# A change to a kernel

A Trainium2 kernel in raw Bass. Each change is traced through the code before it is run; then its result is given, and at the end why.

## The inputs

From the reference program:

~~~python
D_MODEL = 1024
BATCH = 1
SEQ = 256
DEPTH = 2
A_HEAD_DIM = 64
A_HEADS = D_MODEL // A_HEAD_DIM
DILATED_PAIRS = ((128, 1), (512, 4), (2048, 16))
DBLK = 128
MLA_HEADS = D_MODEL // 64
Q_RANK = 3 * D_MODEL // 8
KV_RANK = D_MODEL // 4
NOPE_DIM = 64
ROPE_DIM = 32
QK_DIM = NOPE_DIM + ROPE_DIM
V_DIM = 64
QBLK = 128
ROPE_THETA = 10000.0
N_EXPERTS = 64
N_GROUPS = 8
TOPK_GROUPS = 4
TOP_K = 6
EXPERT_DIM = D_MODEL // 4
SHARED_DIM = D_MODEL // 4
ROUTED_SCALE = 2.5
EXPERT_BLOCK = 256
NORM_EPS = 1e-6
kernel_name = 'yoco_dilated_mla_moe_adaln_block'
_drawn_inputs = setup_inputs
def setup_inputs(seed: int = 0) -> dict:
    key = jax.random.key(seed)
    ks = jax.random.split(key, 40)
    ctr = [0]
    def nxt():
        ctr[0] += 1
        return ks[ctr[0] - 1]
    f32 = jnp.float32
    D = D_MODEL
    n_a, n_b = _layer_split()
    def w(shape, fan_in, scale=1.0):
        return jax.random.normal(nxt(), shape, f32) * (scale * fan_in ** -0.5)
    def gain(shape):
        return 1.0 + 0.05 * jax.random.normal(nxt(), shape, f32)
    def small(shape, s):
        return s * jax.random.normal(nxt(), shape, f32)
    x = jax.random.normal(nxt(), (BATCH, SEQ, D), f32)
    c = jax.random.normal(nxt(), (BATCH, D), f32)
    pos = (jnp.arange(SEQ, dtype=jnp.int32)[None, :]
           + jax.random.randint(nxt(), (BATCH, 1), 0, 64, dtype=jnp.int32))
    return {
        'x': x, 'c': c, 'pos': pos,
        'ada_w': w((DEPTH, D, 6 * D), D, 0.5),
        'ada_b': small((DEPTH, 6 * D), 0.05),
        'norm1_g': gain((DEPTH, D)),
        'norm2_g': gain((DEPTH, D)),
        'a_w_qkv': w((n_a, D, 3 * A_HEADS * A_HEAD_DIM), D),
        'a_q_norm': gain((n_a, A_HEAD_DIM)),
        'a_k_norm': gain((n_a, A_HEAD_DIM)),
        'a_w_o': w((n_a, A_HEADS * A_HEAD_DIM, D), A_HEADS * A_HEAD_DIM),
        'kv_ada_w': w((D, 2 * D), D, 0.5),
        'kv_ada_b': small((2 * D,), 0.05),
        'kv_norm_g': gain((D,)),
        'kv_w_down': w((D, KV_RANK + ROPE_DIM), D),
        'kv_latent_norm': gain((KV_RANK,)),
        'kv_w_uk': w((KV_RANK, MLA_HEADS * NOPE_DIM), KV_RANK),
        'kv_w_uv': w((KV_RANK, MLA_HEADS * V_DIM), KV_RANK),
        'kv_k_norm': gain((QK_DIM,)),
        'b_w_dq': w((n_b, D, Q_RANK), D),
        'b_q_latent_norm': gain((n_b, Q_RANK)),
        'b_w_uq': w((n_b, Q_RANK, MLA_HEADS * QK_DIM), Q_RANK),
        'b_q_norm': gain((n_b, QK_DIM)),
        'b_w_o': w((n_b, MLA_HEADS * V_DIM, D), MLA_HEADS * V_DIM),
        'moe_w_router': w((DEPTH, D, N_EXPERTS), D),
        'moe_router_bias': small((DEPTH, N_EXPERTS), 0.01),
        'moe_w_gate_up': w((DEPTH, N_EXPERTS, D, 2 * EXPERT_DIM), D),
        'moe_w_down': w((DEPTH, N_EXPERTS, EXPERT_DIM, D), EXPERT_DIM),
        'moe_shared_gate_up': w((DEPTH, D, 2 * SHARED_DIM), D),
        'moe_shared_down': w((DEPTH, SHARED_DIM, D), SHARED_DIM),
    }
def setup_inputs(seed=0):
    import zlib
    import numpy as np
    out = dict(_drawn_inputs(seed))
    spreads = {}
    factors = {'kv_norm_g': 4.284,
     'kv_latent_norm': 3.358,
     'kv_k_norm': 5.584,
     'b_q_latent_norm': 4.97,
     'b_q_norm': 7.57}
    for name, (base, spread) in spreads.items():
        noise = np.random.default_rng([zlib.crc32(name.encode()), seed]).standard_normal(out[name].shape)
        drawn = base * np.exp(spread * noise) if base else spread * noise
        out[name] = __import__('jax').numpy.asarray(drawn.astype(out[name].dtype))
    for name, factor in factors.items():
        out[name] = (out[name] * factor).astype(out[name].dtype)
    return out
~~~

## The kernel

This version passes the check below. Parts that the changes do not touch are left out, as marked.

~~~python
import itertools
from contextlib import ExitStack
import numpy as np
import concourse.bass as bass
from concourse import mybir
P = 128
F32 = mybir.dt.float32
F32R = mybir.dt.float32r
I32 = mybir.dt.int32
ALU = mybir.AluOpType
ACT = mybir.ActivationFunctionType
AX_X = mybir.AxisListType.X
N = 256
NT = N // P
D = 1024
KT = D // P
H = 16
HD = 64
# ... lines 19 to 42 left out
SC = 3 * P
# ... lines 44 to 54 left out
        for s0 in range(0, width, tile):
# ... lines 56 to 103 left out
def assign_units():
    turn_of = {turn: i for i, turn in enumerate(reading_order())}
    def turn_read(item):
        kind, j, half = item
# ... lines 108 to 115 left out
    for p in range(2, NP):
        loads.append([item for item in weight_items(p) if item not in unit] + ([SHARED] if p == SHARED_DOWN - 1 else []))
        for item in loads[-1]:
            i = min(range(len(free)), key=lambda i: free[i])
            _, u = free.pop(i)
# ... lines 121 to 131 left out
NCONST = _at
# ... lines 133 to 167 left out
def build(nc: bass.Bass, t: dict, out: bass.AP):
    with ExitStack() as ctx:
        sems = {}
        def sem(name):
            if name not in sems:
                sems[name] = ctx.enter_context(nc.semaphore(name))
            return sems[name]
        def sb(name, shape, dt=F32, scope=ctx):
            return scope.enter_context(nc.sbuf_tensor(name, shape, dt))
        bank = [ctx.enter_context(nc.psum_tensor(f"bank{i}", [P, 512], F32)) for i in range(8)]
        x = sb("x", [P, NT, D])
        xn = sb("xn", [P, NT, D])
        hT = sb("hT", [P, KT, N])
        gate_all = sb("gate", [P, 3, D])
        gate = gate_all[:, 1:3, :]
# ... lines 183 to 189 left out
        cst = sb("cst", [P, NCONST])
# ... lines 191 to 205 left out
        def col(name, i=0, n=1, rows=P):
            return vcol[0:rows, VR[name][0] + i:VR[name][0] + i + n]
        with ExitStack() as early:
            rows_a = sb("rows_a", [P, P], scope=early)
            rows_b = sb("rows_b", [P, P], scope=early)
        with ExitStack() as att:
            qT = sb("qT", [P, H, N], scope=att)
            kT = sb("kT", [P, H, N], scope=att)
            v_sb = sb("v_sb", [P, NT, D], scope=att)
# ... lines 215 to 229 left out
            with ExitStack() as heads:
                s_sb = sb("s_sb", [P, 4, SC], scope=heads)
                p_sb = sb("p_sb", [P, 4, SC], scope=heads)
                pT_sb = sb("pT_sb", [P, 4, SC], scope=heads)
# ... lines 234 to 255 left out
            hkvT = qT[:, 0:8, :]
# ... lines 257 to 298 left out
        junk = sb("junk", [P, D])
# ... lines 300 to 407 left out
        def slot(name):
            i = number[name]
            _, _, k, n = chunks[i]
# ... lines 411 to 438 left out
        def _(sp):
            def load_chunks(names):
                for name in names:
                    i = number[name]
                    _, src, k, n = chunks[i]
# ... lines 444 to 454 left out
            def gate_bias(l, g):
                c0 = (2 + 3 * g) * D
                sp.dma_start(gate[:, g, :], t["ada_b"][l:l + 1, c0:c0 + D].broadcast_to([P, D])).then_inc(sem("gate_in"), 16)
            def unit_load(l, item, e=None):
# ... lines 459 to 463 left out
                elif u == 12:
                    sp.wait_ge(sem("xT_ps"), 4 * (2 * l + 2))
# ... lines 466 to 471 left out
                if item == SHARED:
                    dst, src = down_of(l, item), by_rows(t["moe_shared_down"][l])
                elif kind == "gu":
                    dst, src = gu_half(l, j, half), gu_src[l](e)[:, half * KT // 2:(half + 1) * KT // 2, :]
                else:
                    dst, src = down_of(l, item), dn_src[l](e)
                sp.dma_start(dst, src).then_inc(sem(f"unit_in{u}"), 16)
# ... lines 479 to 494 left out
            for l in range(2):
                if l == 0:
# ... lines 497 to 504 left out
                    sp.wait_ge(sem("rows_zero"), 1)
                    for dst, src in ROWS_B:
                        sp.dma_start(dst, src).then_inc(sem("rows_b_in"), 16)
# ... lines 508 to 510 left out
                    sp.dma_start(cst[:, NCONST_A:NCONST], t["consts"][:, NCONST_A:NCONST]).then_inc(sem("mask_in"), 16)
# ... lines 512 to 526 left out
                    sp.wait_ge(sem("xT_ps"), 4)
# ... lines 528 to 541 left out
                    sp.dma_start(ropeg[:, 0, :], t["b_q_norm"][0:1, HD:QK].broadcast_to([P, ROPE])).then_inc(sem("router_in"), 16)
# ... lines 543 to 569 left out
                for items in LOADS:
# ... lines 571 to 577 left out
                    if items is LOADS[-1]:
# ... lines 579 to 612 left out
        def _(pe):
# ... lines 614 to 617 left out
            def used(name, ins):
                ins.then_inc(sem(f"chunk_used{ring_of(number[name])}"), 1)
            def mm(o, a, b, first, last):
# ... lines 621 to 627 stand in the diff
                    for kk in range(2):
                        for ti in range(NT):
                            k = 2 * j + kk
                            last = tr(bank[j][:, kk * N + ti * P:kk * N + (ti + 1) * P], xn[:, ti, k * P:(k + 1) * P])
                    last.then_inc(sem("xT_ps"), 1)
                if n == 3:
# ... lines 634 to 639 stand in the diff
                pe.wait_ge(sem("row_sb"), ADA_TURN[g] + 1)
                for m in range(4):
                    last = mm(bank[7][:, m:m + 13:4], row_of[g][:, m * P:(m + 1) * P], const("quarters"), True, True)
                last.then_inc(sem("ada_ps"), 1)
            def ada_sums(g):
                pe.wait_ge(sem("mod_sb"), ADA_TURN[g])
                pe.wait_ge(sem("gate_sb"), GATES_BY[g])
# ... lines 647 to 653 left out
                for q in range(4):
                    last = mm(bank[7][32 * q:32 * q + 1, :], const("ones")[:, 0:1], sums[:, q * 512:(q + 1) * 512], True, True)
                last.then_inc(sem("ada_sums"), 1)
            def ada_steps(g, k0, k1):
                if k0 == 0:
                    pe.wait_ge(sem("mod_sb"), ADA_TURN[g])
                    pe.wait_ge(sem("gate_sb"), GATES_BY[g])
                for k in range(k0, k1):
                    w = use(("ada", g, k))
                    for q in range(4):
                        last = mm(bank[7][32 * q:32 * q + 1, :], csilu[:, k:k + 1], w[:, 0, q * 512:(q + 1) * 512], k == 0,
                                  k == KT - 1)
                    used(("ada", g, k), last)
            def gate_half(n, half, b=7):
# ... lines 668 to 670 left out
                if n != 1 and b == 7:
                    pe.wait_ge(sem("gate_sb"), 2 * n + half)
                mm(bank[b][:, :], const("quarters")[:, q:q + 1].broadcast_to([P, P]), row_of[g][:, :], True, True)\
                    .then_inc(sem("gate_ps"), 1)
            def attention(l, q_of, k_of):
                heads, pairs = H * l, H // 2 * l
                def scores(g):
                    if g >= 2:
                        pe.wait_ge(sem("s_ready"), heads + 2 * g - 2)
                    for c0, c1, kn in ((0, P, P), (P, SC, N)):
                        for h in (2 * g, 2 * g + 1):
                            last = mm(bank[h % 4][:, c0:c1], q_of(h)[:, c0:c0 + P], k_of(h)[:, 0:kn], True, True)
                    last.then_inc(sem("s_ps"), 1)
                def p_transposes(h):
                    pe.wait_ge(sem("p_norm"), heads + h + 1)
                    if h >= 2:
                        pe.wait_ge(sem("pT_sb"), heads + h - 1)
                    for c in range(3):
                        last = tr(bank[4 + h % 2][:, c * P:(c + 1) * P], p_sb[:, h % 4, c * P:(c + 1) * P])
                    last.then_inc(sem("pT_ps"), 1)
                def values(g):
# ... lines 692 to 702 stand in the diff
                    for k in range(k0, k1):
                        pe.wait_ge(sem("o_sb"), pairs + k + 1)
                        for ti in range(NT):
                            last = nc.tensor.matmul(bank[WO_BANK[0]][:, ti * N:(ti + 1) * N], hT[:, k, ti * P:(ti + 1) * P], w[:, k, :],
                                                    start=k == 0 and ti == 0, stop=k == KT - 1, skip_group_check=True)
                    if k1 == KT:
                        used(("wo", l, 0), last)
                for g in range(H // 2 + 3):
                    if g < H // 2:
                        scores(g)
                        if l == 0 and g == 0:
                            ada_columns(2)
# ... lines 715 to 723 stand in the diff
                            for half in range(2):
                                mm(bank[6 + half][:, :], const("ones"), diag[:, 4 * half:4 * half + 4, :]
                                   .rearrange("p k n -> p (k n)"), True, True).then_inc(sem("gate_ps"), 1)
                    if g == 3:
                        pe.wait_ge(sem("gate_sb"), 2 * l + 4)
                    if g == H // 2:
# ... lines 730 to 732 left out
                    if g == H // 2 + 1:
                        first_output(4, 5)
                    if 2 <= g < H // 2 + 2:
# ... lines 736 to 739 left out
                    if g == H // 2 + 1:
                        first_output(5, 6)
                first_output(6, KT)
                for c in range(1, 4):
# ... lines 744 to 748 left out
                    for ti in range(NT):
                        for k in range(KT):
                            last = mm(bank[WO_BANK[c]][:, ti * N:(ti + 1) * N], hT[:, k, ti * P:(ti + 1) * P], w[:, k, :],
                                      k == 0, k == KT - 1)
                    if c < 3:
                        used(("wo", l, c), last)
# ... lines 755 to 766 stand in the diff
                            last = nc.tensor.matmul(bank[4][:, ti * E:(ti + 1) * E], hT[:, k, ti * P:(ti + 1) * P],
                                                    w_router[:, k, :], start=k == 0 and ti == 0, stop=k == KT - 1,
                                                    skip_group_check=True)
                last.then_inc(sem("logits"), 1)
                for j in range(4):
                    ti, half = j // 2, j % 2
                    for k in range(4):
                        last = tr(bank[j][:, k * P:(k + 1) * P], hT[:, 4 * half + k, ti * P:(ti + 1) * P])
                    last.then_inc(sem("h_ps"), 1)
                def shared_gate_up(j, f, b):
                    w = use(("sgu", l, j))
                    for k in range(KT):
                        last = mm(bank[b][:, f * N:(f + 1) * N], w[:, k, f * P:(f + 1) * P], hT[:, k, :], k == 0, k == KT - 1)
                    if f == FE // P - 1:
                        used(("sgu", l, j), last)
                pe.wait_ge(sem("gate_sb"), 6 * l + 2)
# ... lines 783 to 785 left out
                mm(bank[4][:, 0:E], const("tri"), chosen[:, 0, :], True, True)
                mm(bank[4][:, E:2 * E], const("ones"), chosen[:, 0, :], True, False)
                mm(bank[4][:, E:2 * E], const("tri"), chosen[:, 1, :], False, True).then_inc(sem("ranks"), 1)
                for ti in range(NT):
                    mm(bank[5][0:E, 0:E], const("ones")[:, 0:E], chosen[:, ti, :], ti == 0, ti == NT - 1)
                for ti in range(NT):
                    last = mm(bank[5][0:E, E:E + 1], chosen[:, ti, :], const("ones")[:, 0:1], ti == 0, ti == NT - 1)
                last.then_inc(sem("ranks"), 1)
                shared_gate_up(0, 1, 6)
                def gather_half(i, half, banks=(4, 7)):
                    pe.wait_ge(sem(f"sel_ready{l}"), i + 1)
                    for kk in range(4):
                        o = bank[banks[kk // 2]][:, (kk % 2) * N:(kk % 2 + 1) * N]
                        for ti in range(NT):
                            for h in (h_hi, h_lo):
                                last = mm(o, h[:, ti, 4 * half + kk, :], sel[:, ti, :], ti == 0 and h is h_hi,
                                          ti == NT - 1 and h is h_lo)
                    last.then_inc(sem(f"gath_done{l}"), 1)
                def gather_pair(p):
                    pe.wait_ge(sem(f"sel_ready{l}"), p - (NP - NP // 2 - 1))
                    for k in range(KT):
                        o = bank[4 if k < 4 else 7][:, (k % 4) * P:(k % 4 + 1) * P]
                        for ti in range(NT):
                            for h in (h_hi, h_lo):
                                last = mm(o, h[:, ti, k, :], sel[:, ti, 0:P], ti == 0 and h is h_hi, ti == NT - 1 and h is h_lo)
# ... lines 811 to 843 left out
                def weights_transposed(turn, at):
                    pe.wait_ge(sem(f"selw_ready{l}"), turn)
# ... lines 846 to 871 left out
                def shared_down():
                    pe.wait_ge(sem("sh_h"), l + 1)
                    pe.wait_ge(sem("shared_gated"), l + 1)
                    for ti in range(NT):
                        for half in range(2):
                            for f in range(2):
                                last = nc.tensor.matmul(bank[2 * ti + half][:, :], sh_h[:, f, ti * P:(ti + 1) * P],
                                                        down_of(l, SHARED)[:, f, half * 512:(half + 1) * 512], start=False, stop=False,
                                                        skip_group_check=True)
# ... lines 881 to 891 left out
                mm(bank[1][0:1, 0:E], const("row")[0:E, :], hot[:, :], True, True).then_inc(sem("tables_ps"), 1)
# ... lines 893 to 904 left out
                mm(bank[1][0:1, 132:133], flag[:, 3:4], const("ones")[0:E, 0:1], True, True).then_inc(sem("tables_ps"), 1)
# ... lines 906 to 926 left out
                mm(bank[5][0:1, 384:384 + OVER], const("row")[0:E, :], onehot[:, 4, :], True, True).then_inc(sem("tables_ps"), 1)
# ... lines 928 to 956 left out
                with pe.If(trips > NP):
                    with pe.Fori(NP, trips) as p:
# ... lines 959 to 963 left out
                        for k in range(KT):
                            for u in range(2):
                                last = mm(bank[5][u * C:(u + 1) * C, :], xg[l][0][:, k, u * C:(u + 1) * C],
# ... lines 967 to 971 left out
                        for half in range(2):
                            for f in range(2):
                                for u in range(2):
                                    last = mm(bank[6 + half][u * C:(u + 1) * C, :], hhT[:, f, u * C:(u + 1) * C],
# ... lines 976 to 978 left out
            def first_transposes(j):
                if j == 3:
                    pe.wait_ge(sem("hT_dve"), 1)
# ... lines 982 to 985 left out
                last.then_inc(sem("xT_ps"), 1)
            def block_sums(j):
# ... lines 988 to 990 left out
                for k in range(2):
                    for q in range(4):
                        last = nc.tensor.matmul(bank[7][32 * q:32 * q + 1, :], csilu[:, 2 * q + k:2 * q + k + 1],
                                                ada_0[j][:, 2 * q + k, :, :].rearrange("p s n -> p (s n)"), start=k == 0,
                                                stop=k == 1, skip_group_check=True)
                last.then_inc(sem("ada_0_used"), 1)
            def block_columns(j):
                pe.wait_ge(sem("row_sb"), j + 1)
                for m in range(4):
                    last = mm(bank[7][:, m:m + 1], ada_row[:, m * P:(m + 1) * P], const("strips"), True, True)
                last.then_inc(sem("ada_ps"), 1)
            def qkv_block(j, cs):
                pe.wait_ge(sem("hT_dve"), j + 1)
                pe.wait_ge(sem(f"qkv_in{j}"), 16)
                for c in cs:
                    for ti in range(NT):
                        for k in range(2):
                            last = nc.tensor.matmul(bank[c][:, ti * N:(ti + 1) * N], hT[:, 2 * j + k, ti * P:(ti + 1) * P],
                                                    qkv_rows[j][:, k, c * N:(c + 1) * N], start=j == 0 and ti == 0 and k == 0,
                                                    stop=j == 3 and k == 1, skip_group_check=True)
                    if j == 3:
# ... lines 1012 to 1027 stand in the diff
                    first_transposes(3)
                if j < 3:
                    block_sums(j + 1)
# ... lines 1031 to 1046 left out
            for c in range(4, 12):
# ... lines 1048 to 1052 left out
                for ti in range(NT):
                    for k in range(KT):
                        last = mm(bank[QKV_BANK[c % 5]][:, ti * N:(ti + 1) * N], hT[:, k, ti * P:(ti + 1) * P], w[:, k, :],
# ... lines 1056 to 1068 left out
            pair = lambda tt: (lambda h: tt[HD * (h % 2):HD * (h % 2) + HD, h // 2, :])
# ... lines 1070 to 1073 left out
            def down_to(name, b, n):
                w = use(name)
                src = hkvT if name[0] == "kvd" else hT
                for ti in range(NT):
                    for k in range(KT):
                        last = mm(bank[b][:, ti * n:(ti + 1) * n], src[:, k, ti * P:(ti + 1) * P], w[:, k, :],
                                  k == 0, k == KT - 1)
                used(name, last)
            def up_row(src, w, kn, n, ti, banks):
                for half, b in enumerate(banks):
                    for k in range(kn):
                        last = mm(bank[b][:, 0:n], src[:, k, ti * P:(ti + 1) * P], w[:, k, half * n:(half + 1) * n],
                                  k == 0, k == kn - 1)
                return last
            def up(name, src, kn, n, banks):
                w = use(name)
                for ti in range(NT):
                    last = up_row(src, w, kn, n, ti, banks[ti])
# ... lines 1092 to 1097 stand in the diff
                for ti in range(NT):
                    last = tr(bank[0][:, kk * N + ti * P:kk * N + (ti + 1) * P], lat_kv[:, ti, kk * P:(kk + 1) * P])
            last.then_inc(sem("latT_ps"), 1)
# ... lines 1101 to 1123 left out
            for g in range(8):
                pe.wait_ge(sem("qk_norm"), g // 2 + 2)
                for side, (src, b) in enumerate(((q_sb, 0), (k_sb, 2))):
# ... lines 1127 to 1146 left out
        def _(act):
# ... lines 1148 to 1150 left out
            def copy(o, i, **kw):
                return nc.scalar.activation(o, i, ACT.Copy, **kw)
            act.dma_start(c_col[:, :], t["c"].rearrange("b (p k) -> p (b k)", p=P))\
               .then_inc(sem("c_in"), 16)
            act.dma_start(cst[:, 0:NCONST_A], t["consts"][:, 0:NCONST_A]).then_inc(sem("const_in"), 16)
            for dst, src in ROWS_A:
                act.dma_start(dst, src).then_inc(sem("rows_in"), 16)
            act.wait_ge(sem("c_in"), 16)
            nc.scalar.activation(csilu[:, :], c_col[:, :], ACT.Silu).then_inc(sem("csilu"), 1)
            def norm_root(n):
                if n == 0:
                    act.wait_ge(sem("x_in"), 16)
                    act.wait_ge(sem("const_in"), 16)
                    for ti in range(NT):
                        link(A, nc.scalar.activation(hT[:, 0:D // N, :].rearrange("p k n -> p (k n)"), x[:, ti, :], ACT.Square,
# ... lines 1166 to 1186 left out
            def ada_rows(g):
                if g in SUMS_TURN:
                    act.wait_ge(sem("ada_sums"), SUMS_TURN[g])
                if g == 6:
                    after(("ada", g, KT - 1))
                copy(row_of[g][:, :], bank[7][:, :]).then_inc(sem("row_sb"), 1)
            def norm(n, outs):
                norm_root(n)
# ... lines 1195 to 1217 stand in the diff
                            if h >= 4:
                                act.wait_ge(sem("pT_ps"), heads + h - 3)
                            for ti, (c0, c1) in enumerate(((0, P), (P, SC))):
# ... lines 1221 to 1235 stand in the diff
                nc.scalar.activation(score[:, :, :].rearrange("p t e -> p (t e)"), bank[4][:, 0:NT * E], ACT.Sigmoid)\
                    .then_inc(sem("score"), 1)
                for j in range(4):
                    act.wait_ge(sem("h_ps"), 4 * l + j + 1)
                    copy(interleaved(h_hi, j), in_order(bank[j])).then_inc(sem("h_act"), 1)
                def gathered(i, half, banks=(4, 7)):
                    act.wait_ge(sem(f"gath_done{l}"), 2 * i + half + 1)
                    for b in (1, 0):
                        k = 4 * half + 2 * b
                        last = copy(xg[l][i % 2][:, k:k + 2, :].rearrange("p k c -> p (k c)"), bank[banks[b]][:, :])
# ... lines 1246 to 1251 left out
                def y_high(p):
                    for half in range(2):
                        c = slice(half * 512, (half + 1) * 512)
                        act.wait_ge(sem(f"y_gated{l}"), 2 * p + 1 + half)
                        copy(y_hi[:, c], bank[6 + half][:, :]).then_inc(sem(f"y_act{l}"), 1)
# ... lines 1257 to 1272 left out
                with act.If(trips > NP):
                    with act.Fori(NP, trips) as p:
                        act.wait_ge(sem(f"gath_done{l}"), p + 1)
                        for b, k in ((7, 4), (4, 0)):
                            last = copy(xg[l][0][:, k:k + 4, 0:P], bank[b][:, :].rearrange("p (k c) -> p k c", c=P))
# ... lines 1278 to 1280 left out
                if l == 1:
                    for half in range(2):
                        act.wait_ge(sem("routed"), 4 * l + 2 * half + 2)
                        c = slice(half * 512, (half + 1) * 512)
                        copy(x[:, 1, c], bank[2 + half][:, :]).then_inc(sem("x_act"), 1)
            for j in range(4):
                act.wait_ge(sem("ada_0_used"), j + 1)
                copy(ada_row[:, :], bank[7][:, :]).then_inc(sem("row_sb"), 1)
            for c in range(12):
                if c == 8:
                    ada_rows(1)
# ... lines 1292 to 1295 left out
                if c < 8:
# ... lines 1297 to 1301 left out
                    nc.scalar.activation(srt[:, c, :], ssq[:, c, :], ACT.Sqrt, bias=eps_c, scale=1.0 / HD)\
                        .then_inc(sem("srt"), 1)
                if c >= 4:
# ... lines 1305 to 1307 left out
                    if b < 4:
                        copy(qT[:, 2 * b:2 * b + 2, :].rearrange("p k n -> p (k n)"), src, scale=qk_gain[:, 0:1])\
                            .then_inc(sem("qkT_sb"), 1)
                    else:
                        copy(kT[:, 2 * b - 8:2 * b - 6, :].rearrange("p k n -> p (k n)"), src).then_inc(sem("qkT_sb"), 1)
            ada_rows(2)
            attention(0)
# ... lines 1315 to 1321 stand in the diff
                link(A, nc.scalar.activation(junk[:, 0:KVR], lat_kv[:, ti, :], ACT.Square, accum_out=small[:, 8 + ti:9 + ti]))
            nc.scalar.activation(small[:, 14:16], small[:, 8:10], ACT.Sqrt, bias=eps_c, scale=1.0 / KVR)\
                .then_inc(sem("lat_rt"), 1)
            act.wait_ge(sem("latT_ps"), 1)
            for kk in range(2):
                last = copy(lat_kvT[:, kk, :], bank[0][:, kk * N:(kk + 1) * N], scale=col("kv_latent_norm", kk))
            last.then_inc(sem("latT_sb"), 1)
            act.wait_ge(sem("lat_raw"), 2)
            for ti in range(NT):
                link(A, nc.scalar.activation(junk[:, 0:QR], lat_q[:, ti, :], ACT.Square, accum_out=small[:, 10 + ti:11 + ti]))
# ... lines 1332 to 1334 left out
            for kk in range(3):
                last = copy(lat_qT[:, kk, :], bank[1 + kk // 2][:, (kk % 2) * N:(kk % 2 + 1) * N],
                            scale=col("b_q_latent_norm", kk))
# ... lines 1338 to 1348 left out
            for j in range(4):
                after(("uq", 1, j))
                heads = slice(4 * j, 4 * j + 4)
                copy(q_sb[:, 1, heads, :], bank[2 * (j % 2) + 1][:, 0:QW].rearrange("p (h d) -> p h d", d=QK))\
# ... lines 1353 to 1356 left out
                nc.scalar.activation(junk[:, 0:2 * QW].rearrange("p (t h d) -> p t h d", t=NT, d=QK), q_sb[:, :, heads, :],
# ... lines 1358 to 1360 left out
            for ti in range(NT):
                copy(v_sb[:, ti, 512:1024], bank[4 + 2 * ti + 1][:, :]).then_inc(sem("up_act"), 1)
            for g in range(8):
                act.wait_ge(sem("mT_ps"), 2 * g + 1)
                copy(qT[0:QK, 2 * g:2 * g + 2, :].rearrange("p k n -> p (k n)"), bank[g % 2][0:QK, :], scale=qk_gain[0:QK, 1:2])\
                    .then_inc(sem("mT_act"), 1)
                if g == 4:
                    ada_rows(4)
            attention(1)
            norm(3, ((3, 72, hT),))
            experts(1)
        @block.vector
        def _(dve):
            V = ["dve", 0, dve]
            v = nc.vector
            def after(name):
# ... lines 1377 to 1382 stand in the diff
                dve.wait_ge(sem("ada_ps"), ADA_TURN[g] + 1)
                v.tensor_tensor(mod[:, 16 * g:16 * g + 16], bank[7][:, 0:16], bias, ALU.add).then_inc(sem("mod_sb"), 1)
                dve.wait_ge(sem("mod_sb"), ADA_TURN[g] + 1)
                if a is not None:
                    v.scalar_tensor_tensor(out=amp[:, a, :], in0=mod[:, s0:s0 + 8], scalar=1.0, in1=gain, op0=ALU.add,
                                           op1=ALU.mult).then_inc(sem("amp"), 1)
            def gate_half(n, half, b=7):
                dve.wait_ge(sem("gate_in"), 16 * min(2 * (n // 2 + 1), 3))
                dve.wait_ge(sem("gate_ps"), 2 * n + half + 1)
                gh = gate[:, n % 2, half * 512:(half + 1) * 512]
                v.tensor_tensor(gh, bank[b][:, :], gh, ALU.add).then_inc(sem("gate_sb"), 1)
# ... lines 1394 to 1433 left out
            def norm(n, outs):
                if n != 2:
                    g = ADA_IN_WO[n // 2]
                    dve.wait_ge(sem("ada_sums"), SUMS_TURN[g])
                    v.tensor_copy(row_of[g][:, :], bank[7][:, :]).then_inc(sem("row_sb"), 1)
                norm_scale(n)
                if n == 1:
                    modulation(3, 2, 56, col("norm1_g", 8, 8))
# ... lines 1442 to 1455 stand in the diff
                    if g == 1 and l == 0:
                        modulation(2, 1, 32, col("norm2_g", 0, 8))
                    if g == 2 and l == 0:
                        gate_half(1, 0, 6)
                        gate_half(1, 1, 7)
# ... lines 1461 to 1468 stand in the diff
                        if g >= 2:
                            dve.wait_ge(sem("p_ready"), heads + 2 * g - 2)
                        if l == 0:
                            for h in both:
                                slope = float(np.exp2(np.float32(-8.0 * (h + 1) / H)))
# ... lines 1474 to 1476 left out
                        for h in both:
                            src, mask = (s_sb[:, h % 4, :], const("logcount")) if l == 0 else (bank[h % 4], const("causal"))
                            for ti, (c0, c1) in enumerate(((0, P), (P, SC))):
                                last = v.tensor_tensor_reduce(out=s_sb[:, h % 4, c0:c1], in0=src[:, c0:c1],
                                                              in1=mask[:, c0:c1], scale=1.0, scalar=-3e38, op0=ALU.add,
                                                              op1=ALU.max, accum_out=smax[:, h, ti:ti + 1])
# ... lines 1483 to 1488 stand in the diff
                        link(V, v.reciprocal(rsum[:, 2 * g - 2:2 * g, :], lsum[:, 2 * g - 2:2 * g, :]))
                        for h in both:
                            for ti, (c0, c1) in enumerate(((0, P), (P, SC))):
                                last = v.tensor_scalar(p_sb[:, h % 4, c0:c1], p_sb[:, h % 4, c0:c1], rsum[:, h, ti:ti + 1],
                                                       None, ALU.mult)
                            last.then_inc(sem("p_norm"), 1)
                dve.wait_ge(sem("gate_sb"), 4 * l + 2)
                steps = iter(range(KT))
                for c in range(4):
                    for _ in range((3, 2, 2, 1)[c]):
# ... lines 1499 to 1503 left out
                    gj = junk[:, (c % 2) * 512:(c % 2) * 512 + 512].rearrange("p (t n) -> p t n", t=NT)
                    link(V, v.tensor_tensor(gj, bank[WO_BANK[c]][:, :].rearrange("p (t n) -> p t n", t=NT),
                                            gate[:, 0:1, c * N:(c + 1) * N].broadcast_to([P, NT, N]), ALU.mult))
                    xs = x[:, :, c * N:(c + 1) * N]
                    v.tensor_tensor(xs, xs, gj, ALU.add).then_inc(sem("x_part"), 1)
            def experts(l):
# ... lines 1510 to 1621 left out
                def outputs(p):
# ... lines 1623 to 1626 left out
                    for half in range(2):
                        dve.wait_ge(sem(f"down_done{l}"), 2 * p + 1 + half)
                        c = slice(half * 512, (half + 1) * 512)
                        v.scalar_tensor_tensor(out=bank[6 + half][:, :], in0=bank[6 + half][:, :], scalar=w_slot[:, :],
                                               in1=gate[:, 1, c], op0=ALU.mult, op1=ALU.mult).then_inc(sem(f"y_gated{l}"), 1)
# ... lines 1632 to 1636 left out
                dve.wait_ge(sem("gate_sb"), 4 * l + 4)
# ... lines 1638 to 1688 left out
            for j in range(4):
                ks = slice(2 * j, 2 * j + 2)
                dve.wait_ge(sem("ada_ps"), j + 1)
                v.tensor_tensor(shift_scale[:, :, ks], bank[7][:, 0:4].rearrange("p (s k) -> p s k", s=2),
                                col("ada_b", 0, 16).rearrange("p (s k) -> p s k", s=2)[:, :, ks], ALU.add).then_inc(sem("mod_sb"), 1)
# ... lines 1694 to 1697 left out
                dve.wait_ge(sem("xT_ps"), j + 1)
# ... lines 1699 to 1702 left out
                last.then_inc(sem("hT_dve"), 1)
# ... lines 1704 to 1715 left out
            for c in range(12):
                turns = iter(BY_DVE.get(c, ()))
                if c == 9:
                    modulation(1)
# ... lines 1720 to 1738 left out
                if c < 8:
                    dve.wait_ge(sem("sq"), c + 1)
                    v.tensor_reduce(ssq[:, c, :], sq[:, c % 2, :].rearrange("p (g d) -> p g d", d=HD), AX_X, ALU.add)\
# ... lines 1742 to 1748 left out
                    v.tensor_tensor(qkn[:, c % 4, :].rearrange("p (g d) -> p g d", d=HD),
                                    bank[QKV_BANK[c % 5]][:, :].rearrange("p (g d) -> p g d", d=HD),
                                    srs[:, c, :].unsqueeze(2).broadcast_to([P, 8, HD]), ALU.mult).then_inc(sem("qkv_sb"), 1)
                else:
                    dve.wait_ge(sem("qkv_ps"), c + 1)
                    v.tensor_copy(v_sb[:, :, (c - 8) * N:(c - 7) * N], bank[QKV_BANK[c % 5]][:, :].rearrange("p (t n) -> p t n", t=NT))\
                        .then_inc(sem("qkv_sb"), 1)
                for g, k in turns:
                    ada_step(g, k)
# ... lines 1758 to 1764 stand in the diff
            after(("kvd", 1, 1))
            v.tensor_copy(flat(kpe[:, :, :]), bank[5][:, 0:NT * ROPE]).then_inc(sem("lat_raw"), 1)
            ada_4_steps(4, 5)
            def latent_norm(n, lat, s0):
                dve.wait_ge(sem("lat_rt"), n + 1)
                link(V, v.reciprocal(small[:, s0 + 4:s0 + 6], small[:, s0:s0 + 2]))
                for ti in range(NT):
                    last = v.tensor_scalar(lat[:, ti, :], lat[:, ti, :], small[:, s0 + 4 + ti:s0 + 5 + ti], None, ALU.mult)
# ... lines 1773 to 1778 left out
            for n, (f, a) in enumerate(((cos, 0), (sin, 1), (sin, 0), (cos, 1))):
                last = v.tensor_tensor(rope_q[:, n, :, :], f, gain_q[:, a:a + 1, :].broadcast_to([P, NT, half_r]), ALU.mult)
            link(V, last)
            def rotate(a, b, fs, shape):
# ... lines 1783 to 1786 left out
                for n, (m, f) in enumerate(zip((a, b, a, b), fs)):
# ... lines 1788 to 1803 left out
            link(V, v.tensor_reduce(hs_row(1), xn[:, :, :].rearrange("p t (h d) -> p (t h) d", d=HD), AX_X, ALU.add))
            v.tensor_tensor(hs_rs[:, 1, :, :], hs_rs[:, 1, :, :], small[:, 12:14].unsqueeze(2).broadcast_to([P, NT, H]), ALU.add)\
# ... lines 1806 to 1839 left out
            for ti in range(NT):
                v.tensor_copy(v_sb[:, ti, 0:512], bank[4 + 2 * ti][:, :]).then_inc(sem("up_dve"), 1)
# ... lines 1842 to 1851 left out
        def _(pool):
            nc.gpsimd.memset(rows_b[:, :], 0.0).then_inc(sem("rows_zero"), 1)
# ... lines 1854 to 1870 left out
~~~

## The check

Each version is built for the chip and then run in the instruction-level simulator with its race detector on. The run must end, and the outputs must be finite and agree with the reference within bounds. A version can fail by a data race, a semaphore race, a deadlock, NaN or inf, wrong values, a read of memory that it has not written, or a refusal by the build. The simulator fills memory that was never written with NaN and refuses most reads of bytes that still belong to an earlier tile.

## Change 1, to the kernel above

~~~diff
--- before.py
+++ after.py
@@ -621,7 +621,12 @@
                 return nc.tensor.matmul(o, a, b, start=first, stop=last)
             def tr(o, a, rows=P):
                 return nc.tensor.transpose(o, a, const("ident")[0:rows, 0:rows])
+            def fill(n, w=None, b=5):
+                w = cst if w is None else w
+                for _ in range(n):
+                    mm(bank[b][:, 0:N], w[:, 0:P], w[:, 0:N], True, True)
             def norm_transposes(n):
+                fill(8 if n == 2 else 1)
                 for j in range(4):
                     if j % 2 == 0:
                         pe.wait_ge(sem("xn_ready"), 2 * n + 1 + j // 2)
@@ -634,6 +639,7 @@
                     gate_half(3, 0)
                     gate_half(3, 1, 6)
                 if n == 2:
+                    fill(2)
                     pe.wait_ge(sem("hT_dve"), 2 * n + 4)
                     pe.wait_ge(sem("hT_act"), 2 * n)
             def ada_columns(g):
@@ -692,11 +698,10 @@
                     pe.wait_ge(sem("pT_sb"), heads + 2 * g + 2)
                     if g >= 1:
                         pe.wait_ge(sem("o_sb"), pairs + g)
-                    for ti, q0, c0 in ((0, 0, 0), (1, P, N)):
+                    for q, c, ti in ((0, 0, 0), (1, 1, 0), (1, 2, 1)):
                         for u, h in enumerate((2 * g, 2 * g + 1)):
-                            last = nc.tensor.matmul(bank[6][u * HD:(u + 1) * HD, q0:N], v_sb[:, ti, h * HD:(h + 1) * HD],
-                                                    pT_sb[:, h % 4, c0:c0 + N - q0], start=ti == 0, stop=ti == 1,
-                                                    skip_group_check=True)
+                            last = mm(bank[6][u * HD:(u + 1) * HD, q * P:(q + 1) * P], v_sb[:, ti, h * HD:(h + 1) * HD],
+                                      pT_sb[:, h % 4, c * P:(c + 1) * P], c < 2, c != 1)
                     last.then_inc(sem("o_ps"), 1)
                 def first_output(k0, k1):
                     w = use(("wo", l, 0))
@@ -715,9 +720,9 @@
                         if l == 0 and g == 1:
                             gate_half(1, 0, 6)
                             gate_half(1, 1, 7)
-                        if l == 0 and 2 <= g < 6:
-                            ada_steps(6, 2 * g - 4, 2 * g - 2)
-                        if l == 0 and g == 6:
+                        if l == 0 and 3 <= g < 7:
+                            ada_steps(6, 2 * g - 6, 2 * g - 4)
+                        if l == 0 and g == 7:
                             ada_columns(6)
                         if l == 1 and g == 1:
                             pe.wait_ge(sem("diag"), 1)
@@ -755,12 +760,12 @@
                     else:
                         last.then_inc(sem("wo_ps"), 1)
                 ada_sums(ADA_IN_WO[l])
+                fill(2)
                 ada_columns(ADA_IN_WO[l])
             def experts(l):
-                n = 2 * l + 1
                 pe.wait_ge(sem("router_in"), 16 * (5 + l))
-                for j, (ready, turn) in enumerate((("hT_dve", 2 * n + 3), ("hT_act", 2 * n - 1), ("hT_dve", 2 * n + 4),
-                                                   ("hT_act", 2 * n))):
+                for j, (ready, turn) in enumerate((("hT_dve", 6 * l + 5), ("hT_act", 6 * l + 1), ("hT_dve", 6 * l + 6),
+                                                   ("hT_act", 6 * l + 2))):
                     pe.wait_ge(sem(ready), turn)
                     for k in (2 * j, 2 * j + 1):
                         for ti in range(NT):
@@ -1012,16 +1017,19 @@
                         last.then_inc(sem("qkv_ps"), 1)
                     elif c == 3:
                         last.then_inc(sem("qkv_rows_used"), 1)
+            pe.wait_ge(sem("bank_zero"), 2)
+            fill(12, gate_all[:, 0, :])
             pe.wait_ge(sem("const_in"), 16)
             pe.wait_ge(sem("rows_in"), 16 * len(ROWS_A))
             tr(bank[0][:, 0:P], rows_a[:, :]).then_inc(sem("vcol_ps"), 1)
+            fill(5)
             pe.wait_ge(sem("csilu"), 1)
-            pe.wait_ge(sem("bank_zero"), 1)
             block_sums(0)
             pe.wait_ge(sem("xn_ready"), 2)
             for j in range(3):
                 first_transposes(j)
             block_columns(0)
+            fill(3, b=3)
             for j in range(4):
                 qkv_block(j, (0,))
                 if j == 0:
@@ -1092,6 +1100,8 @@
                 used(name, last)
             down_to(("kvd", 1, 0), 4, KVR)
             down_to(("kvd", 1, 1), 5, ROPE)
+            pe.wait_ge(sem("hT_dve"), 10)
+            pe.wait_ge(sem("hT_act"), 6)
             down_to(("dq", 1, 0), 6, 256)
             pe.wait_ge(sem("lat_n"), 1)
             for kk in range(2):
@@ -1195,23 +1205,17 @@
                 if n != 2:
                     nc.scalar.activation(small[:, 34:35], eps_c, ACT.Sigmoid)
                 act.wait_ge(sem("amp"), AMP_TURN[n])
-                for j in (1, 3):
-                    act.wait_ge(sem("xT_ps"), 4 * n + j + 1)
-                    for a, s0, dst in outs:
+                for a, s0, dst in outs:
+                    for j in (1, 3):
+                        act.wait_ge(sem("xT_ps"), 4 * n + j + 1)
                         for kk in range(2):
                             k = 2 * j + kk
                             last = nc.scalar.activation(dst[:, k, :], bank[j][:, kk * N:(kk + 1) * N], ACT.Identity,
                                                         bias=mod[:, s0 + k:s0 + k + 1], scale=amp[:, a, k:k + 1])
-                    last.then_inc(sem("hT_act"), 1)
+                        last.then_inc(sem("hT_act"), 1)
             def attention(l):
                 heads, pairs = H * l, H // 2 * l
-                for g in range(H // 2 + 3):
-                    if l == 0 and g == 6:
-                        ada_rows(6)
-                    if l == 1 and g == 2:
-                        for half in range(2):
-                            act.wait_ge(sem("gate_ps"), 4 + half + 1)
-                            copy(gate[:, 0, half * 512:(half + 1) * 512], bank[6 + half][:, :]).then_inc(sem("gate_sb"), 1)
+                def exponentials(g):
                     if g < H // 2:
                         for h in (2 * g, 2 * g + 1):
                             act.wait_ge(sem("s_ready"), heads + h + 1)
@@ -1221,15 +1225,32 @@
                                 last = nc.scalar.activation(p_sb[:, h % 4, c0:c1], s_sb[:, h % 4, c0:c1], ACT.Exp,
                                                             bias=nmax[:, h, ti:ti + 1], accum_out=lsum[:, h, ti:ti + 1])
                             last.then_inc(sem("p_ready"), 1)
+                def turned(g):
                     if 2 <= g < H // 2 + 2:
                         if g >= 4:
                             act.wait_ge(sem("o_ps"), pairs + g - 3)
                         for h in (2 * g - 4, 2 * g - 3):
                             act.wait_ge(sem("pT_ps"), heads + h + 1)
                             copy(pT_sb[:, h % 4, :], bank[4 + h % 2][:, 0:SC]).then_inc(sem("pT_sb"), 1)
+                def output(g):
                     if g >= 3:
                         act.wait_ge(sem("o_ps"), pairs + g - 2)
                         copy(hT[:, g - 3, :], bank[6][:, 0:N]).then_inc(sem("o_sb"), 1)
+                for g in range(H // 2 + 3):
+                    if l == 0 and g == 7:
+                        ada_rows(6)
+                    if l == 1 and g == 2:
+                        for half in range(2):
+                            act.wait_ge(sem("gate_ps"), 4 + half + 1)
+                            copy(gate[:, 0, half * 512:(half + 1) * 512], bank[6 + half][:, :]).then_inc(sem("gate_sb"), 1)
+                    if l == 1:
+                        turned(g)
+                        output(g)
+                        exponentials(g)
+                    else:
+                        exponentials(g)
+                        turned(g)
+                        output(g)
                 root_table(l)
             def experts(l):
                 act.wait_ge(sem("logits"), l + 1)
@@ -1315,7 +1336,7 @@
             norm(1, ((1, 24, hT),))
             experts(0)
             root_table(2)
-            norm(2, ((2, 48, hT), (4, 96, hkvT)))
+            norm(2, ((4, 96, hkvT), (2, 48, hT)))
             act.wait_ge(sem("lat_raw"), 1)
             for ti in range(NT):
                 nc.scalar.activation(junk[:, 512 + ti * ROPE:512 + (ti + 1) * ROPE], kpe[:, ti, :], ACT.Square, accum_out=small[:, 12 + ti:13 + ti])
@@ -1377,6 +1398,7 @@
                 freed(dve, name)
             def flat(a):
                 return a.rearrange("p a b -> p (a b)")
+            v.memset(gate_all[:, 0, 0:N], 0.0).then_inc(sem("bank_zero"), 1)
             v.memset(bank[7][:, :], 0.0).then_inc(sem("bank_zero"), 1)
             def modulation(g, a=None, s0=None, gain=None):
                 bias = col("kv_ada_b", 0, 16) if g == 6 else col("ada_b", 16 * g, 16)
@@ -1442,14 +1464,14 @@
                 if n == 3:
                     modulation(5, 3, 80, col("norm2_g", 8, 8))
                 dve.wait_ge(sem("amp"), AMP_TURN[n])
-                for j in (0, 2):
-                    dve.wait_ge(sem("xT_ps"), 4 * n + j + 1)
-                    for a, s0, dst in outs:
+                for a, s0, dst in outs:
+                    for j in (0, 2):
+                        dve.wait_ge(sem("xT_ps"), 4 * n + j + 1)
                         for kk in range(2):
                             k = 2 * j + kk
                             last = v.tensor_scalar(dst[:, k, :], bank[j][:, kk * N:(kk + 1) * N], amp[:, a, k:k + 1],
                                                    mod[:, s0 + k:s0 + k + 1], ALU.mult, ALU.add)
-                    last.then_inc(sem("hT_dve"), 1)
+                        last.then_inc(sem("hT_dve"), 1)
             def attention(l):
                 heads, pairs = H * l, H // 2 * l
                 for g in range(H // 2 + 1):
@@ -1461,8 +1483,6 @@
                     if g == 0 and l == 1:
                         v.tensor_tensor(diag[:, :, :], const("ident").unsqueeze(1).broadcast_to([P, KT, P]),
                                         mod[:, 64:72].unsqueeze(2).broadcast_to([P, KT, P]), ALU.mult).then_inc(sem("diag"), 1)
-                    if g == 7 and l == 0:
-                        modulation(6, 4, 104, col("kv_norm_g", 0, 8))
                     if g < H // 2:
                         both = (2 * g, 2 * g + 1)
                         dve.wait_ge(sem("s_ps"), pairs + g + 1)
@@ -1483,6 +1503,8 @@
                         link(V, last)
                         v.tensor_scalar(nmax[:, 2 * g:2 * g + 2, :], smax[:, 2 * g:2 * g + 2, :], -1.0, None, ALU.mult)\
                             .then_inc(sem("s_ready"), 2)
+                    if g == 7 and l == 0:
+                        modulation(6, 4, 104, col("kv_norm_g", 0, 8))
                     if g >= 1:
                         both = (2 * g - 2, 2 * g - 1)
                         dve.wait_ge(sem("p_ready"), heads + 2 * g)
@@ -1758,7 +1780,7 @@
             attention(0)
             norm(1, ((1, 24, hT),))
             experts(0)
-            norm(2, ((2, 48, hT), (4, 96, hkvT)))
+            norm(2, ((4, 96, hkvT), (2, 48, hT)))
             ada_4_steps(0, 4)
             after(("kvd", 1, 0))
             link(V, v.tensor_copy(flat(lat_kv[:, :, :]), bank[4][:, :]))
~~~

### Trace

1. The hunks in order.
   - PE gains `fill`, plain matmuls into `bank[b][:, 0:N]`, default bank 5, called at the head of `norm_transposes` and before its n == 2 waits.
   - `values` splits its bank 6 products into 128-column pieces with new start flags.
   - `ada_steps(6)` and `ada_columns(6)` go one trip later on bank 7.
   - `fill(2)` goes between `ada_sums` and `ada_columns`; the router waits are renumbered.
   - The PE prologue gains fills on banks 5 and 3, and `bank_zero` is awaited at 2.
   - `dq` gains two waits.
   - ACT and DVE `norm` swap the loops over outputs and j and increment per output; norm 2's outputs are swapped.
   - ACT attention is cut into three functions, reordered for l == 1; `ada_rows(6)` moves to g == 7.
   - DVE clears `gate_all[:, 0, 0:N]`, and `modulation(6)` moves below `s_ready`.

2. `fill(12, gate_all[:, 0, :])`: who writes those bytes first? DVE runs `v.memset(gate_all[:, 0, 0:N], 0.0)` and then the bank 7 memset, each adding 1 to `bank_zero`. PE waits for 2, so both have landed. The operands are `w[:, 0:128]` and `w[:, 0:256]`, inside the cleared range. The removed `bank_zero` 1 wait before `block_sums(0)` is covered by the earlier and stronger wait. `gate` is `gate_all[:, 1:3]`, so the gate-bias DMA lands elsewhere.

3. `fill(5)` reads `cst[:, 0:256]` after `const_in` 16, which covers columns 0 to NCONST_A. The value of NCONST_A is in left-out lines. The identity alone takes 128, and `eps_c`, `quarters` and `strips` are also needed early. The printed lines do not contradict 256 but do not prove it; some risk remains.

4. Does `fill(3, b=3)` meet a reader of bank 3? The banks of `first_transposes` are in left-out lines. Bank 3's visible use here is qkv column c = 3, after this point on the same engine. Its start is `j == 0 and ti == 0 and k == 0`, and by the Trainium skill's PSUM page such a first matmul clears the whole bank's bits in the quadrants it writes. The bits set by the fill therefore do no harm.

5. Bank 5 in the later fills: could ACT still be reading it? In attention its reader is `copy(pT_sb..., bank[4 + h % 2][:, 0:SC])`. `values(7)` waits `pT_sb` at heads + 16, which is every copy; `ada_sums` and norms 1 and 3 come later. For norm 2 the Fori's bank 5 feeds `hhT`, which PE needs for the down matmuls. The remaining expert readers are left out. Then `kvd` writes bank 5 on the same queue after the fills.

6. `values`, by hand. c = 0: q = 0, ti = 0, columns 0:128, start and stop. c = 1: q = 1, ti = 0, columns 128:256, start, no stop. c = 2: q = 1, ti = 1, same columns, no start, stop. The old products took `pT_sb` 0:256 with v row-tile 0 and 256:384 with tile 1; the pieces are the same. The second start clears bits over columns 0:128 too, but not data, and that group has ended. u = 0 and u = 1 write partitions 0:64 and 64:128, which are different quadrants, so the interleaved starts do not clear each other. Dropping `skip_group_check` leaves two partition halves of one bank open together; the Fori matmuls on bank 5 already do that through `mm` with k outside u. Sums are preserved.

7. Ada 6: g = 3, 4, 5, 6 give k ranges 0:2, 2:4, 4:6, 6:8, all eight. The first waits `GATES_BY[6]`; DVE does `gate_half(1, ...)` at its g = 2, before its score waits. At g = 7 PE runs `scores(7)`, which needs `s_ready` 12 (DVE trips 0 to 5), then `ada_columns(6)`, which needs ACT's `row_sb`.

8. Can ACT reach `ada_rows(6)` at trip 7? Its trip 6 needs `s_ready` 14, from `scores(6)` and DVE trip 6; `pT_ps` 10, from PE trip 6 with `p_norm` 10 out of DVE trip 5; and `o_ps` 4. None needs PE trip 7's columns. DVE then reads bank 7 in `modulation(6)` after `s_ready` 16, and `ada_ps` comes from PE after `scores(7)`. ACT's next exponentials need only `s_ready`, already given. No cycle forms. `ada_sums` later waits `mod_sb` before it writes bank 7.

9. Norm counts. `hT_dve`: the prologue gives 4, norm 1 reaches 6, norm 2 reaches 8 for `hkvT` and 10 for `hT`, norm 3 reaches 12. `hT_act`: 2, then 4 and 6, then 8. The router waits: l = 0 gives 5, 1, 6, 2; l = 1 gives 11, 7, 12, 8, in step with j = 0, 1, 2, 3. At n == 2 the waits are 2n + 4 = 8 and 2n = 4, so `hkvT` is whole before `kvd`. The added 10 and 6 precede `dq`, which reads `hT`.

10. With the wait weakened at n == 2, can PE overwrite banks 0 to 3 while they are read the second time? Between the two waits PE writes only banks 4 and 5. After 10 and 6 both engines have finished all reads of banks 0 to 3. The latent transpose into bank 0 follows. That closes the suspicion.

11. ACT for l == 1 runs `turned`, `output`, `exponentials`. Trip 2: `turned(2)` needs `pT_ps` heads + 2, hence `p_norm` from DVE trip 1, hence `p_ready` heads + 2 from ACT trip 0. A middle trip g: `p_norm` for pair g - 2 needs `exponentials(g - 2)` and `scores(g - 1)`; `output(g)` needs `o_ps` g - 2, that is `values(g - 3)`, which waits `pT_sb` from `turned(g - 1)` and `o_sb` from `output(g - 1)`. Neither requires `exponentials(g)`. DVE's trip g needs only `exponentials(g - 2)` before `s_ready`. At g = 8 to 10 exponentials are skipped and the tail drains.

12. Buffer reuse under that order: `p_sb` still waits `pT_ps` at heads + h - 3, and `pT_sb` still waits `o_ps` at pairs + g - 3, which covers the values that last read those slots. Gate copies at g == 2 still precede `gate_sb` at PE's g == 3, so bank 6 is free for `values(0)`.

13. Weighing. No printed line yields a failure. The riskiest new access is the early `fill(5)` over `cst[:, 0:256]`, resting on `pe.wait_ge(sem("const_in"), 16)` and the unseen NCONST_A; next is the bank 3 fill. The renumbered `hT_dve` and `hT_act` waits, the likeliest place for a slip, agree at every use. The forecast is that the version passes.

Verdict before the run: it passes the check (chance of passing: 82 in 100).

### Result

The version passed the check. It also gave the right result on a Trainium2 chip.

## Why change 1 passed

A near version failed with a data race:

~~~text
RaceCondition: Single-core race (core 0)
WRITE(junk) without proper synchronization with prior op WRITE(rows_b) which is Pool instruction #5, but this WRITE is only synchronized with Pool instructions through #4.
Prior Instruction I-12512 :  PL Memset out=[dt.float32@rows_b_set:[[128, 128], [1, 128]]] mode=Const constant=0  update:S[rows_zero]++1
Current Instruction I-10470 : DVE Memset out=[dt.float32@junk_set:[[1024, 128], [1, 256]]] mode=Const constant=0  update:S[bank_zero]++1
~~~

From that version to this one:

~~~diff
--- before.py
+++ after.py
@@ -622,8 +622,8 @@
             def tr(o, a, rows=P):
                 return nc.tensor.transpose(o, a, const("ident")[0:rows, 0:rows])
-            def fill(n, w=None):
+            def fill(n, w=None, b=5):
                 w = cst if w is None else w
                 for _ in range(n):
-                    mm(bank[5][:, 0:N], w[:, 0:P], w[:, 0:N], True, True)
+                    mm(bank[b][:, 0:N], w[:, 0:P], w[:, 0:N], True, True)
             def norm_transposes(n):
                 fill(8 if n == 2 else 1)
@@ -1019,5 +1019,5 @@
                         last.then_inc(sem("qkv_rows_used"), 1)
             pe.wait_ge(sem("bank_zero"), 2)
-            fill(12, junk)
+            fill(12, gate_all[:, 0, :])
             pe.wait_ge(sem("const_in"), 16)
             pe.wait_ge(sem("rows_in"), 16 * len(ROWS_A))
@@ -1030,5 +1030,5 @@
                 first_transposes(j)
             block_columns(0)
-            fill(3)
+            fill(3, b=3)
             for j in range(4):
                 qkv_block(j, (0,))
@@ -1399,5 +1399,5 @@
             def flat(a):
                 return a.rearrange("p a b -> p (a b)")
-            v.memset(junk[:, 0:N], 0.0).then_inc(sem("bank_zero"), 1)
+            v.memset(gate_all[:, 0, 0:N], 0.0).then_inc(sem("bank_zero"), 1)
             v.memset(bank[7][:, :], 0.0).then_inc(sem("bank_zero"), 1)
             def modulation(g, a=None, s0=None, gain=None):
~~~

The place most easily broken is the operand of the earliest `fill`, which PE runs before it waits for any constants. It needs bytes that DVE clears at the very start, with nothing earlier still owning them. Here DVE runs `v.memset(gate_all[:, 0, 0:N], 0.0)` and PE waits `bank_zero` at 2 before `fill(12, gate_all[:, 0, :])`. `gate_all` is taken with `sb` in the outermost scope, before `rows_a` and `rows_b`, so it shares no bytes with them.

The near version cleared `junk[:, 0:N]` instead. `junk` is allocated after the `early`, `att` and `heads` scopes have closed, and the message shows its bytes overlapping `rows_b`: the DVE Memset of 256 columns of `junk_set` is unordered against the Pool Memset of `rows_b_set`, which increments `rows_zero`. No wait on `rows_zero` stands before the DVE memset. The rule, from the message, is that two engines' writes to the same bytes need a semaphore order.

The near version also left `fill(3)` on bank 5; this version moves it to bank 3. The message names no fault there. On bank 3, the later qkv group starts with `start=j == 0 and ti == 0 and k == 0`, which by the Trainium skill's PSUM page clears the bits.

The trace in hindsight. The forecast was right. Step 2 decided the place the near version broke: it matched the clear, the wait at 2 and the operand ranges. It noted only that the gate DMA lands in `gate_all[:, 1:3]`, and did not compare the allocation with `rows_b`.

Recounted: `hT_dve` 4, 6, 8, 10, 12 and `hT_act` 2, 4, 6, 8 fit every printed wait; the ada ranges cover all eight k; `s_ready` 12, 14 and 16 and `pT_ps` 10 agree with the loops. One sentence is false: step 8 says that ACT's next exponentials need only `s_ready`, but for h = 14 and 15 they also wait `pT_ps` at `heads + h - 3`, which is 11 and 12. The conclusion stands: ACT runs `ada_rows(6)` before those waits, and the `p_norm` 12 behind them comes from DVE trip 6, before `modulation(6)`, so no cycle forms.

Step 3 rested on the unseen NCONST_A, step 4 on the unseen banks of `first_transposes`, and step 5 on left-out expert readers of bank 5. The pass settles these for the simulator; the chip run gave the right result too.

To carry over. When an early instruction borrows a buffer as scratch, check where that buffer is allocated: one taken after scoped buffers may share their bytes, so a write to it and the other engine's write to the old owner must be ordered, one before the other.
